# A change to a kernel

A Trainium2 kernel in Tile for eight cores. Each change is traced through the code before it is run; then its result is given, and at the end why.

## The inputs

From the reference program:

~~~python
D_MODEL = 2048
BATCH = 1
SEQ = 256
DEPTH = 1
DA_HEADS = 8
DA_HEAD_DIM = 64
DA_V_DIM = 2 * DA_HEAD_DIM
NSA_HEADS = 16
NSA_KV_GROUPS = 4
NSA_HEADS_PER_GROUP = NSA_HEADS // NSA_KV_GROUPS
NSA_HEAD_DIM = 64
CMP_BLOCK = 32
CMP_STRIDE = 16
CMP_HIDDEN = 256
SLC_BLOCK = 64
SLC_TOPK = 16
N_LOCAL_BLOCKS = 2
WINDOW = 512
Q_BLOCK = 128
REL_BUCKETS = 32
REL_MAX_DIST = 128
REL_HEADS = DA_HEADS + NSA_HEADS
PEER_HEADS = 8
PEER_NKEYS = 128
PEER_EXPERTS = PEER_NKEYS * PEER_NKEYS
PEER_KEY_DIM = 128
PEER_TOPK = 16
PEER_CHUNK = 128
DN_ALPHA = (2 * DEPTH) ** 0.25
DN_BETA = (8 * DEPTH) ** -0.25
LN_EPS = 1e-5
NEG = -1e30
FORCE_SCORE = 1e4
DA_QK_W = DA_HEADS * 2 * DA_HEAD_DIM
DA_V_W = DA_HEADS * DA_V_DIM
NSA_Q_W = NSA_HEADS * NSA_HEAD_DIM
NSA_KV_W = NSA_KV_GROUPS * NSA_HEAD_DIM
NSA_GATE_W = 3 * NSA_HEADS
IN_SIZES = (DA_QK_W, DA_QK_W, DA_V_W, NSA_Q_W, NSA_KV_W, NSA_KV_W, NSA_KV_W, NSA_KV_W, NSA_KV_W, NSA_KV_W, NSA_GATE_W, D_MODEL, D_MODEL)
~~~

The reference program's inputs, by name, type and shape, before any split over the cores:

~~~text
x: bfloat16 [1, 256, 2048]
w_in: bfloat16 [1, 2048, 9776]
da_lam_q: bfloat16 [1, 2, 64]
da_lam_k: bfloat16 [1, 2, 64]
da_subln_g: bfloat16 [1, 128]
cmp_pe_k: bfloat16 [1, 32, 64]
cmp_w1_k: bfloat16 [1, 2048, 256]
cmp_w2_k: bfloat16 [1, 256, 64]
cmp_pe_v: bfloat16 [1, 32, 64]
cmp_w1_v: bfloat16 [1, 2048, 256]
cmp_w2_v: bfloat16 [1, 256, 64]
w_branch_da: bfloat16 [1, 1024, 2048]
w_branch_nsa: bfloat16 [1, 1024, 2048]
w_out: bfloat16 [1, 2048, 2048]
ln1_g: bfloat16 [1, 2048]
ln1_b: bfloat16 [1, 2048]
peer_wq: bfloat16 [1, 2048, 1024]
peer_subkey1: bfloat16 [1, 128, 64]
peer_subkey2: bfloat16 [1, 128, 64]
peer_u: bfloat16 [1, 16384, 2048]
peer_v: bfloat16 [1, 16384, 2048]
ln2_g: bfloat16 [1, 2048]
ln2_b: bfloat16 [1, 2048]
rel_bias: bfloat16 [32, 24]
~~~

## The kernel

This version passes the check below. Parts that the changes do not touch are left out, as marked.

~~~python
import numpy as np
import concourse.bass as bass
from concourse import mybir
BF = mybir.dt.bfloat16
F32 = mybir.dt.float32
U32 = mybir.dt.uint32
AF = mybir.ActivationFunctionType
ALU = mybir.AluOpType
AX = mybir.AxisListType
GROUPS = [list(range(8))]
AXES = ("core_a", "core_b", "hbm")
ALPHA = 2.0 ** 0.25
NEG = -1e30
EPS = 1e-5
GC = 2.0 * 0.7978845608028654
def input_shard_spec():
    return {
        "peer_u": (None, AXES, None),
        "peer_v": (None, AXES, None),
        "w_branch_da": (None, None, AXES),
        "w_branch_nsa": (None, None, AXES),
        "w_out": (None, None, AXES),
        "peer_wq": (None, None, AXES),
    }
def _buckets():
    dist = np.arange(256)
    n = dist.astype(np.float32)
    nf = np.maximum(n, np.float32(1))
    large = 16 + (
        np.log(nf / np.float32(16)) / np.float32(np.log(8.0)) * np.float32(16)
    ).astype(np.int32)
    large = np.minimum(large, 31)
    return np.where(dist < 16, dist, large)
def _consts():
# ... lines 35 to 41 left out
    for qt in range(2):
# ... lines 43 to 52 left out
    for j in range(383):
        d = 255 - j
        if d >= 0:
            m[bk[d], j] = 1.0
        else:
            m[32, j] = 1.0
    return c.astype(bf), m.astype(bf)
def kernel(tc, ins, outs):
    nc = tc.nc
    V, S, P, T, Q = nc.vector, nc.scalar, nc.gpsimd, nc.tensor, nc.sync
    pid = nc.partition_id()
    pidh = pid // 2
    cst_np, m_np = _consts()
    cst_d = nc.inline_tensor(cst_np, name="cst_tab")
    m_d = nc.inline_tensor(m_np, name="bkt_tab")
    w_in = ins["w_in"][0]
    with tc.sbuf_pool(name="keep", bufs=1) as kp, tc.sbuf_pool(name="ring", bufs=1) as rg:
        NA, NU = 10, 16
        def col(w, c0, n):
            return w[:, bass.ds(c0, n)].rearrange("(k p) c -> p k c", p=128)
        def slot(shape):
            return rg.tile(shape, BF, name="ra", bufs=NA)
        def big(shape):
            return rg.tile(shape, BF, name="big", bufs=5)
        cst = kp.tile([128, 768], BF, name="cst")
        ident = cst[:, 0:128]
        anti = cst[:, 128:256]
        iota = cst[:, 256:384]
        bk = kp.tile([33, 384], BF, name="bk")
        tab = kp.tile([33, 3], BF, name="tab")
        V.memset(tab[32:33, :], NEG)
        xT = big([128, 16, 256])
        oT = kp.tile([128, 2, 256], BF, name="oT")
        sg = kp.tile([128, 4, 256], BF, name="sg")
        ones = kp.tile([128, 1], BF, name="ones")
        V.memset(ones[:], 1.0)
        avg8 = kp.tile([8, 128], F32, name="avg8")
        V.memset(avg8[:], 1.0 / 2048.0)
        idf = kp.tile([128, 128], F32, name="idf")
        epst = kp.tile([128, 1], F32, name="epst")
        V.memset(epst[:], EPS)
        one = kp.tile([128, 1], F32, name="one")
        V.memset(one[:], 1.0)
        psum = tc.psum_pool(name="psf", bufs=1)
        pq = psum.__enter__()
        class PS:
            NB = {"acc": 2, "log": 2, "wtp": 1, "tp": 1, "ut": 2}
            def tile(self, shape, dt, name):
                return pq.tile(shape, dt, name=name, bufs=self.NB[name])
        pp = PS()
        front = tc.sbuf_pool(name="front", bufs=1)
        fp = front.__enter__()
        S.preload_act_table_set("natural_log_exp_and_others")
        ET = mybir.EngineType
        xn = [slot([128, 2048]) for _ in range(2)]
        lqk = fp.tile([128, 2, 2, 64], BF, name="lqk")
        subg = fp.tile([128, 1], BF, name="subg")
        pen = fp.tile([32, 2, 64], BF, name="pen")
        ldm = tc.manual_schedule(engines={ET.Pool, ET.SP})
        ldm.__enter__()
        warm = fp.tile([128, 512], BF, name="warm")
        V.memset(warm[:], 0.0)
        tabf = fp.tile([32, 24], BF, name="tabf")
        Q.dma_start(out=tabf[:], in_=ins["rel_bias"][:, :])
        S.dma_start(out=bk[:], in_=m_d[:, :])
        S.dma_start(out=xn[1][:], in_=ins["x"][0][128:256, :])
        Q.dma_start(out=cst[:], in_=cst_d[:, :])
        Q.dma_start(out=xn[0][:], in_=ins["x"][0][0:128, :])
        pv = nc.vector.partition_id()
        V.tensor_copy(tab[0:32, 0:1], tabf[:, bass.ds(pv, 1)])
        V.tensor_copy(tab[0:32, 1:3], tabf[:, bass.ds(pv * 2 + 8, 2)])
        bps = pp.tile([3, 384], F32, name="acc")
        T.matmul(bps[:], lhsT=tab[:], rhs=bk[:], start=True, stop=True)
        bsb = fp.tile([3, 384], BF, name="bsb")
        V.tensor_copy(bsb[:], bps[:])
        def keep_warm(ps, n):
            for _ in range(n):
                T.matmul(ps, lhsT=warm[:, 0:ps.shape[0]], rhs=warm[:, 0:ps.shape[1]], start=True, stop=True)
        wps = pp.tile([128, 512], F32, name="acc")
        keep_warm(wps[:], 8)
        vecd = nc.dram_tensor("biasvec", [3, 384], BF, kind="Internal")
        Q.dma_start(out=vecd[:, :], in_=bsb[:])
        V.tensor_copy(idf[:], ident)
        trev = fp.tile([128, 3, 256], BF, name="trev")
        P.dma_start(out=pen[:, 0, :], in_=ins["cmp_pe_k"][0])
        P.dma_start(out=pen[:, 1, :], in_=ins["cmp_pe_v"][0])
        def col_load(out, c0, n):
            Q.dma_start(out=out, in_=col(w_in, c0, n))
        def wl(parts):
            t = slot([128, 16, 128])
            o = 0
            for c0, n in parts:
                col_load(t[:, :, o:o + n], c0, n)
                o += n
            return t
        def kvoff(kind):
            return pidh * 64 + (4096 + 256 * kind)
        w1 = []
        def w1_load():
            l8 = len(w1)
            t = slot([128, 8, 256])
            for i, nm in enumerate(("cmp_w1_k", "cmp_w1_v")):
                Q.dma_start(out=t[64 * i:64 * i + 64],
                            in_=ins[nm][0][l8 * 512:l8 * 512 + 512, :].rearrange("(l d) c -> d l c", d=64))
            w1.append(t)
        wqn = wl([(pid * 128 + 3072, 128)])
        Q.dma_start(out=trev[:], in_=bass.AP(vecd, 0, [[1, 128], [384, 3], [1, 256]]))
        wkk = wl([(kvoff(2), 64), (kvoff(4), 64)])
        wgs = fp.tile([128, 16, 6], BF, name="wgs")
        col_load(wgs[:], pid * 6 + 5632, 6)
        wkv = wl([(kvoff(0), 64), (kvoff(1), 64)])
        w1_load()
        w1_load()
        w1_load()
        w1_load()
        wqd = wl([(pid * 128, 128)])
        wkd = wl([(pid * 128 + 1024, 128)])
        wv = big([128, 16, 256])
        col_load(wv[:, :, 128:192], kvoff(3), 64)
        col_load(wv[:, :, 192:256], kvoff(5), 64)
        col_load(wv[:, :, 0:128], pid * 128 + 2048, 128)
        wmg = [[], []]
        wb = [None, None]
        for b in (1, 0):
            for hk in range(2):
                t = slot([128, 8, 256])
                Q.dma_start(out=t[:], in_=w_in[hk * 1024:hk * 1024 + 1024, bass.ds(pid * 256 + (5680 + 2048 * b), 256)]
                            .rearrange("(k p) c -> p k c", p=128))
                wmg[b].append(t)
        for b in (1, 0):
            nm = ("w_branch_da", "w_branch_nsa")[b]
            wb[b] = kp.tile([128, 8, 256], BF, name=nm + "_s")
            Q.dma_start(out=wb[b][:], in_=ins[nm][0].rearrange("(k p) c -> p k c", p=128))
        uns = []
        bulk = []
        def bulk_load(out, in_, after=None):
            h = out.shape[1] // 2
            for s in (slice(0, h), slice(h, 2 * h)):
                ld = Q.dma_start(out=out[:, s], in_=in_[:, s])
                if after is not None:
                    tc.add_manual_dep(ld.ins, after.ins.name, mybir.DependencyInfo(
                        mybir.DependencyClass.Sync, mybir.DependencyReason.DATA), reason="background load")
                    after = None
                if len(bulk) >= 3:
                    tc.add_manual_dep(ld.ins, bulk[-3].ins.name, mybir.DependencyInfo(
                        mybir.DependencyClass.Sync, mybir.DependencyReason.DATA), reason="background load")
                bulk.append(ld)
        def uload(n):
            for _ in range(n):
                e = len(uns)
                un = slot([128, 2048])
                bulk_load(un[:], ins["peer_u"][0][e * 128:(e + 1) * 128, :])
                uns.append(un)
        uload(3)
        wo = kp.tile([128, 16, 256], BF, name="wo")
        for hk in range(2):
            bulk_load(wo[:, hk * 8:hk * 8 + 8, :],
                      ins["w_out"][0][hk * 1024:hk * 1024 + 1024, :].rearrange("(k p) c -> p k c", p=128))
        uload(7)
        wq = kp.tile([128, 16, 128], BF, name="wq")
        w2k = fp.tile([128, 2, 64], BF, name="w2k")
        P.dma_start(out=w2k[:], in_=ins["cmp_w2_k"][0].rearrange("(k p) d -> p k d", p=128))
        w2v = fp.tile([128, 2, 64], BF, name="w2v")
# ... lines 216 to 219 left out
        sk = kp.tile([128, 2, 64], BF, name="sk")
        P.dma_start(out=sk[:, 0, :], in_=ins["peer_subkey1"][0])
        P.dma_start(out=sk[:, 1, :], in_=ins["peer_subkey2"][0])
        lno = kp.tile([128, 2, 2], BF, name="lno")
        P.dma_start(out=lno[:, 0, :], in_=ins["ln1_g"][0][bass.ds(pid * 256, 256)].rearrange("(k p) -> p k", p=128))
        P.dma_start(out=lno[:, 1, :], in_=ins["ln1_b"][0][bass.ds(pid * 256, 256)].rearrange("(k p) -> p k", p=128))
        ln2 = kp.tile([128, 2, 256], BF, name="ln2")
        for i, nm in enumerate(("ln2_g", "ln2_b")):
            P.dma_start(out=ln2[:, i, :], in_=ins[nm][0].rearrange("(q o c) -> q o c", q=8, o=1).to_broadcast([8, 16, 256]))
        subgf = fp.tile([128, 1], F32, name="subgf")
# ... lines 230 to 233 left out
        for tt in range(2):
            for g in range(2):
                tp = pp.tile([128, 8, 128], BF, name="log")
                for k in range(8):
                    kk_ = g * 8 + k
                    T.transpose(tp[:, k, :], xn[tt][:, kk_ * 128:(kk_ + 1) * 128], ident)
                if g == 0:
                    V.tensor_copy(xT[:, g * 8:g * 8 + 8, tt * 128:(tt + 1) * 128], tp[:])
                else:
                    S.copy(xT[:, g * 8:g * 8 + 8, tt * 128:(tt + 1) * 128], tp[:])
        def projT(lhs, w=0):
            ps = pp.tile([128, 256], F32, name="acc")
            keep_warm(ps[:], w)
            for k in range(16):
                T.matmul(ps[:], lhsT=lhs(k), rhs=xT[:, k, :], start=(k == 0), stop=(k == 15))
            return ps
        def diag(scal, nm):
            d = fp.tile([128, 128], BF, name=nm)
            V.tensor_scalar(out=d[:], in0=ident, scalar1=scal, scalar2=None, op0=ALU.mult)
            return d
        def softmax(ls, nm):
            mxn = fp.tile([128, 2], F32, name="mx" + nm)
            pr = fp.tile([128, 2, 256], BF, name="pr" + nm)
            sm = fp.tile([128, 2], F32, name="sm" + nm)
            for m in range(2):
                nk = ls[m].shape[-1]
                V.tensor_reduce(out=mxn[:, m:m + 1], in_=ls[m], axis=AX.X, op=ALU.max, negate=True)
                S.activation(out=pr[:, m, 0:nk], in_=ls[m], func=AF.Exp,
                             bias=mxn[:, m:m + 1], accum_out=sm[:, m:m + 1])
            return pr, sm
        def logits(nk, qs, q, k, m, tr, tag, w=0):
            lm = pp.tile([128, 256], F32, name=tag)
            keep_warm(lm[:], w)
            T.matmul(lm[:, 0:nk], lhsT=q[64 * m:64 * m + 64, qs], rhs=k[64 * m:64 * m + 64, 0:nk],
                     start=True, stop=False)
            T.matmul(lm[:, 0:nk], lhsT=anti, rhs=trev[:, tr, 256 - nk:256], start=False, stop=True)
            return lm[:, 0:nk]
        def qsl(qt):
            return slice(qt * 128, qt * 128 + 128)
        nlam = fp.tile([128, 1], F32, name="nlam")
        qd = fp.tile([128, 256], BF, name="qd")
        kd = fp.tile([128, 256], BF, name="kd")
        qnf = fp.tile([128, 256], F32, name="qnf")
        qn = fp.tile([128, 256], BF, name="qn")
        qsw = fp.tile([128, 256], BF, name="qsw")
        kk = fp.tile([128, 256], BF, name="kk")
        vn = fp.tile([128, 2, 256], BF, name="vn")
        gsg = fp.tile([128, 2, 6], F32, name="gsg")
        kB = fp.tile([128, 272], BF, name="kB")
        kA = fp.tile([128, 256], BF, name="kA")
        def proj_v(c0):
            for tt in range(2):
                ps = pp.tile([128, 512], F32, name="ut" if c0 else "acc")
                if tt == 0 and c0:
                    keep_warm(ps[:], 3)
                ps = ps[:, 0:128]
                for k in range(16):
                    T.matmul(ps, lhsT=xT[:, k, tt * 128:(tt + 1) * 128], rhs=wv[:, k, c0:c0 + 128],
                             start=(k == 0), stop=(k == 15))
                if tt == 0 and c0 == 0:
                    V.tensor_copy(vn[:, tt, c0:c0 + 128], ps)
                else:
                    S.copy(vn[:, tt, c0:c0 + 128], ps)
        def lam():
            lpr = fp.tile([128, 2, 64], F32, name="lpr")
            V.tensor_tensor(out=lpr[:], in0=lqk[:, 0], in1=lqk[:, 1], op=ALU.mult)
            lsm = fp.tile([128, 2], F32, name="lsm")
            V.tensor_reduce(out=lsm[:], in_=lpr[:], axis=AX.X, op=ALU.add)
            S.activation(out=lsm[:], in_=lsm[:], func=AF.Exp)
            V.tensor_tensor(out=nlam[:], in0=lsm[:, 1:2], in1=lsm[:, 0:1], op=ALU.subtract)
            V.tensor_scalar(out=nlam[:], in0=nlam[:], scalar1=-0.2, scalar2=None, op0=ALU.add)
        def da(qt):
            nkb = qt + 1
            nk = 128 * nkb
            qs = qsl(qt)
            pr, rs = softmax([logits(nk, qs, qd, kd, m, 0, ("log", "acc")[qt]) for m in range(2)], f"d{qt}")
            yield
            V.reciprocal(rs[:], rs[:])
            w2_ = fp.tile([128, 1], F32, name=f"w2_{qt}")
            V.tensor_tensor(out=w2_[:], in0=rs[:, 1:2], in1=nlam[:], op=ALU.mult)
            d0 = diag(rs[:, 0:1], f"d0{qt}")
            d1 = diag(w2_[:], f"d1{qt}")
            wt_ps = pp.tile([128, 2, 128], F32, name="wtp")
            for kb in range(nkb):
                T.matmul(wt_ps[:, kb, :], lhsT=pr[:, 0, kb * 128:kb * 128 + 128], rhs=d0[:], start=True, stop=False)
                T.matmul(wt_ps[:, kb, :], lhsT=pr[:, 1, kb * 128:kb * 128 + 128], rhs=d1[:], start=False, stop=True)
            wt = fp.tile([128, 2, 128], BF, name=f"wt{qt}")
            V.tensor_copy(wt[:, 0:nkb, :], wt_ps[:, 0:nkb, :])
            yield
            o_ps = pp.tile([128, 128], F32, name="tp")
            for kb in range(nkb):
                T.matmul(o_ps[:], lhsT=wt[:, kb, :], rhs=vn[:, kb, 0:128], start=(kb == 0), stop=(kb == nkb - 1))
            junk = fp.tile([128, 128], BF, name="junk")
            ssq = fp.tile([128, 1], F32, name=f"ssq{qt}")
# ... lines 328 to 330 left out
            on = fp.tile([128, 128], BF, name=f"on{qt}")
            V.tensor_scalar(out=on[:], in0=o_ps[:], scalar1=ssq[:], scalar2=0.8, op0=ALU.mult, op1=ALU.mult)
            yield
            ot_ps = pp.tile([128, 128], BF, name="wtp")
            T.transpose(ot_ps[:], on[:], ident)
            V.tensor_scalar(out=oT[:, 0, qs], in0=ot_ps[:], scalar1=subgf[:], scalar2=None, op0=ALU.mult)
            yield
        cm = {}
        def cmp():
            hp = fp.tile([16, 2, 256], F32, name="hp")
            pss = [pp.tile([16, 256], F32, name="ut") for _ in range(2)]
            for l in range(32):
                src = kA if l < 16 else kB
                for i in range(2):
                    T.matmul(pss[i][:], lhsT=src[64 * i:64 * i + 64, l:l + 241:16],
                             rhs=w1[l // 8][64 * i:64 * i + 64, l % 8, :], start=(l == 0), stop=(l == 31))
                if l % 8 == 7:
                    yield
            V.tensor_copy(hp[:, 0, :], pss[0][:])
            S.copy(hp[:, 1, :], pss[1][:])
            yield
            hpw = pp.tile([128, 512], F32, name="tp")
            keep_warm(hpw[:], 3)
            hps = hpw[:, 0:64].rearrange("p (a b) -> p a b", a=4)
            for i in range(2):
                for j in range(2):
                    T.matmul(hps[:, i * 2 + j, 0:15], lhsT=hp[:, i, j * 128:(j + 1) * 128], rhs=sel16[:, 0:15],
                             start=True, stop=True)
            hx = fp.tile([128, 4, 15], F32, name="hx")
            V.tensor_copy(hx[:], hps[:, :, 0:15])
            hu = fp.tile([128, 4, 15], F32, name="hu")
            V.tensor_tensor(out=hu[:], in0=hx[:], in1=hx[:], op=ALU.mult)
            V.tensor_scalar(out=hu[:], in0=hu[:], scalar1=0.044715, scalar2=1.0, op0=ALU.mult, op1=ALU.add)
            V.tensor_tensor(out=hu[:], in0=hu[:], in1=hx[:], op=ALU.mult)
# ... lines 365 to 369 left out
            hTk = fp.tile([128, 2, 15], F32, name="hTk")
            V.tensor_tensor(out=hTk[:], in0=hu[:, 0:2], in1=hx[:, 0:2], op=ALU.mult)
            hTv = fp.tile([128, 2, 15], BF, name="hTv")
            V.tensor_tensor(out=hTv[:], in0=hu[:, 2:4], in1=hx[:, 2:4], op=ALU.mult)
            yield
            kps = pp.tile([128, 16], F32, name="tp")
# ... lines 376 to 378 left out
            kcc = fp.tile([128, 16], F32, name="kcc")
            V.tensor_copy(kcc[:, 0:15], kps[:, 0:15])
            vps = pp.tile([15, 64], F32, name="wtp")
            for j in range(2):
                T.matmul(vps[:], lhsT=hTv[:, j, :], rhs=w2v[:, j, :], start=(j == 0), stop=(j == 1))
            vcc = fp.tile([15, 64], BF, name="vcc")
# ... lines 385 to 387 left out
            lcps = [pp.tile([128, 2, 16], F32, name="ut") for _ in range(2)]
            for qt in range(2):
                for i in range(2):
                    T.matmul(lcps[i][:, qt, 0:15], lhsT=qnf[64 * i:64 * i + 64, qsl(qt)],
                             rhs=kcc[64 * i:64 * i + 64, 0:15], start=True, stop=True)
            lcs = fp.tile([128, 2, 2, 15], F32, name="lcs")
# ... lines 394 to 396 left out
            cmx = fp.tile([128, 4], F32, name="cmx")
# ... lines 398 to 402 left out
            pcb = fp.tile([128, 4, 16], BF, name="pcb")
# ... lines 404 to 407 left out
            csm = fp.tile([128, 4], F32, name="csm")
# ... lines 409 to 415 left out
            cps = pp.tile([16, 4, 128], F32, name="wtp")
            for g in range(4):
                T.matmul(cps[0:15, g, :], lhsT=pcb[:, g, 0:15], rhs=dcs[g][:], start=True, stop=True)
            pct = fp.tile([16, 4, 128], BF, name="pct")
            S.copy(pct[0:15], cps[0:15])
            cm["p"] = pct
            yield
        pts = [fp.tile([128, 2, 2, 2, 128], BF, name=f"pt{qt}") for qt in range(2)]
        def nsa(qt, i):
            nkb = qt + 1
            nk = 128 * nkb
            pr, rs = softmax([logits(nk, qsl(qt), qn if b == i else qsw, kk, b, 1 + i, ("log", "acc")[i], 4 - 4 * min(qt + i + b, 1)) for b in range(2)], f"n{i}{qt}")
            yield
            V.reciprocal(rs[:], rs[:])
            V.tensor_tensor(out=rs[:], in0=rs[:], in1=gsg[:, qt, 3 * i + 1:3 * i + 3], op=ALU.mult)
            p_ps = pp.tile([128, 2, 2, 128], F32, name="wtp" if i == 0 else "tp")
            keep_warm(p_ps[:].rearrange("p a b c -> p (a b c)"), (4, 1)[qt] if i == 0 else 1)
            for b in range(2):
                db = diag(rs[:, b:b + 1], f"db{i}{b}")
                for kb in range(nkb):
                    T.matmul(p_ps[:, b, kb, :], lhsT=pr[:, b, kb * 128:kb * 128 + 128], rhs=db[:],
                             start=True, stop=True)
            if i == 0:
                V.tensor_copy(pts[qt][:, i, :, 0:nkb, :], p_ps[:, :, 0:nkb, :])
            else:
                S.copy(pts[qt][:, i, :, 0:nkb, :], p_ps[:, :, 0:nkb, :])
            yield
        def nsa_out(qt):
            nkb = qt + 1
            on_ps = pp.tile([128, 128], F32, name="ut")
            for i in range(2):
                oo = on_ps[64 * i:64 * i + 64, :]
                for b in range(2):
                    for kb in range(nkb):
                        T.matmul(oo, lhsT=vn[:, kb, 128 + 64 * b:192 + 64 * b], rhs=pts[qt][:, i, b, kb, :],
                                 start=(b == 0 and kb == 0), stop=False)
                T.matmul(oo, lhsT=cm["v"][:], rhs=cm["p"][0:15, 2 * qt + i, :], start=False, stop=True)
            if qt == 0:
                V.tensor_copy(oT[:, 1, qsl(qt)], on_ps[:])
            else:
                S.copy(oT[:, 1, qsl(qt)], on_ps[:])
        gps = {}
        def gate_mm(b, jt, q):
            if q == 0:
                gps[b, jt] = pp.tile([128, 256], F32, name="log")
            for k in range(4 * q, 4 * q + 4):
                T.matmul(gps[b, jt][:], lhsT=wmg[b][k // 8][:, k % 8, jt * 128:jt * 128 + 128], rhs=xT[:, k, :],
                         start=(k == 0), stop=(k == 15))
        sges = {}
        def gate_cl(b, jt):
            sges[b, jt] = fp.tile([128, 256], F32, name="sge", bufs=4)
            V.tensor_scalar(out=sges[b, jt][:], in0=gps[b, jt][:], scalar1=-80.0, scalar2=None, op0=ALU.max)
        def gate_ev(b, jt):
            sge = sges[b, jt]
            S.activation(out=sge[:], in_=sge[:], func=AF.Exp, scale=-1.0)
            S.activation(out=sge[:], in_=sge[:], func=AF.Ln, bias=one[:])
            S.activation(out=sg[:, b * 2 + jt, :], in_=sge[:], func=AF.Exp, scale=-1.0)
        def allgather(dst, src, repeat, **kw):
            with tc.collective(replica_groups=GROUPS, shared_outs=[dst], sems=1) as cc:
                (sem,) = cc.sems
                inc = cc.remote_dma_broadcast_einops(dst, src, remote_sem=sem, repeat=repeat, **kw)
                cc.wait_inc(sem, inc, acquire=[dst])
        def alltoall(dst, src, rearrange, **kw):
            with tc.collective(replica_groups=GROUPS, shared_outs=[dst], sems=1) as cc:
                (sem,) = cc.sems
                inc = cc.remote_dma_broadcast_einops(dst, src, remote_sem=sem, rearrange=rearrange, **kw)
                cc.wait_inc(sem, inc, acquire=[dst])
        sel16 = fp.tile([16, 16], F32, name="sel16")
        V.tensor_copy(sel16[:], cst[0:16, 464:480])
        w2kf = fp.tile([128, 2, 2, 64], F32, name="w2kf")
        P.tensor_copy(out=w2kf[:, :, 0, :], in_=w2k[:])
        P.tensor_copy(out=w2kf[:, :, 1, :], in_=w2k[:])
        da0, da1, cg = da(0), da(1), cmp()
        n = [[nsa(qt, i) for i in range(2)] for qt in range(2)]
        oall = big([128, 2, 8, 256])
        ps = projT(lambda k: wqn[:, k, :])
        S.activation(out=qn[:], in_=ps[:], func=AF.Copy, scale=0.125)
        V.tensor_scalar(out=qnf[:], in0=ps[:], scalar1=0.125, scalar2=None, op0=ALU.mult)
        ps = pp.tile([128, 256], F32, name="acc")
        keep_warm(ps[:], 4)
        T.matmul(ps[:], lhsT=cst[:, 512:640], rhs=qn[:], start=True, stop=True)
        V.tensor_copy(qsw[:], ps[:])
        pps = pp.tile([128, 32], BF, name="tp")
        T.transpose(pps[:], pen[:].rearrange("p a d -> p (a d)"), ident[0:32, 0:32])
        V.tensor_copy(kA[:, 240:256], pps[:, 0:16])
        V.tensor_copy(kB[:, 256:272], pps[:, 16:32])
        ps = projT(lambda k: wkk[:, k, :], 9)
        S.copy(kk[:], ps[:])
        next(n[0][0])
        ps = pp.tile([128, 2, 8], F32, name="acc")
        for tt in range(2):
            for k in range(16):
                T.matmul(ps[:, tt, 0:6], lhsT=xT[:, k, tt * 128:(tt + 1) * 128], rhs=wgs[:, k, :],
                         start=(k == 0), stop=(k == 15))
        V.tensor_scalar(out=gsg[:], in0=ps[:, :, 0:6], scalar1=-80.0, scalar2=None, op0=ALU.max)
        S.activation(out=gsg[:], in_=gsg[:], func=AF.Exp, scale=-1.0)
        V.tensor_scalar(out=gsg[:], in0=gsg[:], scalar1=1.0, scalar2=None, op0=ALU.add)
        V.reciprocal(gsg[:], gsg[:])
        next(n[0][1])
        ps = projT(lambda k: wkv[:, k, :], 6)
        V.tensor_copy(kB[:, 0:256], ps[:])
        S.copy(kA[:, 0:240], ps[:, 0:240])
        next(n[0][0])
        lam()
        next(n[1][0])
        next(cg)
        next(n[0][1])
        next(n[1][1])
        next(cg)
        next(n[1][0])
        next(cg)
        next(n[1][1])
        next(cg)
        next(cg)
        ps = projT(lambda k: wqd[:, k, :])
        V.tensor_scalar(out=qd[:], in0=ps[:], scalar1=0.125, scalar2=None, op0=ALU.mult)
        next(cg)
        ps = projT(lambda k: wkd[:, k, :])
        S.copy(kd[:], ps[:])
        next(cg)
        next(da0)
        next(cg)
        next(da1)
        next(cg)
        next(da0)
        proj_v(128)
        next(cg)
        next(da1)
        proj_v(0)
        next(cg)
        next(da0)
        nsa_out(0)
        nsa_out(1)
        next(da1)
        gate_mm(1, 0, 0)
        next(da0)
        gate_mm(1, 0, 1)
        gate_mm(1, 0, 2)
        next(da1)
        with tc.collective(replica_groups=GROUPS, shared_outs=[oall[:]], sems=2) as cc:
            inc = [cc.remote_dma_broadcast_einops(oall[:, b], oT[:, b, :], remote_sem=cc.sems[b],
                                                  repeat="R p f -> S p R f") for b in (1, 0)]
            for b in (1, 0):
                cc.wait_inc(cc.sems[b], inc[1 - b], acquire=[oall[:, b]])
        gate_mm(1, 0, 3)
        gate_cl(1, 0)
        gate_ev(1, 0)
        for q in range(4):
            gate_mm(1, 1, q)
        gate_cl(1, 1)
        gate_ev(1, 1)
        for q in range(4):
            gate_mm(0, 0, q)
        gate_cl(0, 0)
        gate_ev(0, 0)
        bps2 = [pp.tile([128, 2, 256], F32, name="acc") for _ in range(2)]
        def branch(jt, b):
            for c in range(8):
                T.matmul(bps2[jt][:, b, :], lhsT=wb[b][:, c, jt * 128:jt * 128 + 128], rhs=oall[:, b, c, :],
                         start=(c == 0), stop=(c == 7))
        for q in range(4):
            gate_mm(0, 1, q)
        gate_cl(0, 1)
        gate_ev(0, 1)
        branch(0, 1)
        branch(1, 1)
        front.__exit__(None, None, None)
        mid = tc.sbuf_pool(name="mid", bufs=1, reuse_waits="tile")
        mp = mid.__enter__()
        uload(4)
        bulk_load(wq[:], ins["peer_wq"][0].rearrange("(k p) c -> p k c", p=128))
        uload(2)
        def f2():
            return mp.tile([128, 2, 256], F32, name="f2", bufs=4)
        uTs = []
        def ut(n, both=True, names=("ut",)):
            for _ in range(n):
                e, g = len(uTs) // 2, len(uTs) % 2
                if g == 0:
                    uT = rg.tile([128, 16, 128], BF, name="uT", bufs=NU)
                else:
                    uT = uTs[-1]
                tp = pp.tile([128, 8, 128], BF, name=names[len(uTs) % len(names)])
                for k in range(8):
                    T.transpose(tp[:, k, :], uns[e][:, (g * 8 + k) * 128:(g * 8 + k + 1) * 128], ident)
                if both and g == 0:
                    V.tensor_copy(uT[:, 0:8, :], tp[:])
                else:
                    S.copy(uT[:, g * 8:g * 8 + 8, :], tp[:])
                uTs.append(uT)
        mx = mp.tile([128, 2, 256], BF, name="mx")
        mall = big([128, 8, 2, 256])
        t0 = mp.tile([128, 2, 256], F32, name="t0")
        for jt in range(2):
            V.tensor_tensor(out=t0[:, jt, :], in0=bps2[jt][:, 1, :], in1=sg[:, 2 + jt, :], op=ALU.mult)
        for jt in range(2):
            branch(jt, 0)
            t1 = mp.tile([128, 256], F32, name="t1")
            V.tensor_tensor(out=t1[:], in0=bps2[jt][:, 0, :], in1=sg[:, jt, :], op=ALU.mult)
            V.tensor_tensor(out=mx[:, jt, :], in0=t0[:, jt, :], in1=t1[:], op=ALU.add)
        with tc.collective(replica_groups=GROUPS, shared_outs=[mall[:]], sems=2) as cc:
            inc = [cc.remote_dma_broadcast_einops(mall[:, :, b, :], mx[:, b, :], remote_sem=cc.sems[b],
# ... lines 618 to 620 left out
        lnof = kp.tile([128, 2, 2], F32, name="lnof")
        V.tensor_copy(lnof[:], lno[:])
        xo = f2()
        V.tensor_scalar(out=xo[:], in0=xT[:, bass.ds(pv * 2, 2), :], scalar1=ALPHA, scalar2=None, op0=ALU.mult)
        ut(8, names=("ut", "log"))
        zz = mp.tile([128, 2, 2, 256], BF, name="zz")
        zf = f2()
        zps = [pp.tile([128, 256], F32, name="acc") for _ in range(2)]
        sps = pp.tile([1, 512], F32, name="tp")
        for kb in range(2):
            for jt in range(2):
                for k in range(8):
                    T.matmul(zps[jt][:], lhsT=wo[:, 2 * k + kb, jt * 128:jt * 128 + 128], rhs=mall[:, k, kb, :],
                             start=(kb == 0 and k == 0), stop=(kb == 1 and k == 7))
        for jt in range(2):
            V.tensor_tensor(out=zf[:, jt, :], in0=xo[:, jt, :], in1=zps[jt][:], op=ALU.add)
            S.activation(out=zz[:, jt, 1, :], in_=zf[:, jt, :], func=AF.Square)
            V.tensor_copy(zz[:, jt, 0, :], zf[:, jt, :])
        for jt in range(2):
            T.matmul(sps[:], lhsT=ones[:], rhs=zz[:, jt].rearrange("p a t -> p (a t)"), start=(jt == 0), stop=(jt == 1))
        st = mp.tile([1, 512], F32, name="st")
        V.tensor_copy(st[:], sps[:])
        sall = mp.tile([8, 512], F32, name="sall")
        allgather(sall[:], st[:], "R p f -> S (R p) f")
        ut(4, names=("ut", "log"))
        bps = pp.tile([128, 2, 256], F32, name="acc")
        T.matmul(bps[:].rearrange("p a t -> p (a t)"), lhsT=avg8[:], rhs=sall[:], start=True, stop=True)
        var = mp.tile([128, 256], F32, name="var")
        S.activation(out=var[:], in_=bps[:, 0, :], func=AF.Square)
        V.tensor_tensor(out=var[:], in0=bps[:, 1, :], in1=var[:], op=ALU.subtract)
        S.activation(out=var[:], in_=var[:], func=AF.Ln, bias=epst[:])
        S.activation(out=var[:], in_=var[:], func=AF.Exp, scale=-0.5)
        V.tensor_tensor(out=zf[:], in0=zf[:], in1=bps[:, 0:1, :].to_broadcast([128, 2, 256]), op=ALU.subtract)
        hb = mp.tile([128, 2, 256], BF, name="hb")
        hT = big([128, 16, 256])
        for b in range(2):
            V.tensor_tensor(out=zf[:, b, :], in0=zf[:, b, :], in1=var[:], op=ALU.mult)
            if b == 0:
                S.activation(out=hb[:, b, :], in_=zf[:, b, :], func=AF.Identity, scale=lnof[:, 0, b:b + 1],
                             bias=lnof[:, 1, b:b + 1])
            else:
                V.tensor_scalar(out=hb[:, b, :], in0=zf[:, b, :], scalar1=lnof[:, 0, b:b + 1],
                                scalar2=lnof[:, 1, b:b + 1], op0=ALU.mult, op1=ALU.add)
        allgather(hT[:].rearrange("p (r b) f -> p r b f", b=2), hb[:], "R p b f -> S p R b f")
        skp = pp.tile([128, 128], BF, name="tp")
        T.transpose(skp[:], sk[:].rearrange("p a d -> p (a d)"), ident)
        skT = mp.tile([128, 128], BF, name="skT")
        V.tensor_copy(skT[:], skp[:])
        ut(12, names=("ut", "log"))
        ga = big([128, 16, 256])
        aps = {}
        def um(e, k0=0, k1=16):
            if e % 2 == 0 and k0 == 0:
                aps[e // 2] = pp.tile([128, 2, 256], F32, name=("log", "log", "wtp", "ut", "ut")[e // 2 % 5])
            ps = aps[e // 2]
            for k in range(k0, k1):
                T.matmul(ps[:, e % 2, :], lhsT=uTs[2 * e][:, k, :], rhs=hT[:, k, :], start=(k == 0), stop=(k == 15))
        def gelu(p):
            S.activation(out=ga[:, 2 * p:2 * p + 2, :], in_=aps[p][:], func=AF.Gelu_apprx_tanh)
        qps = pp.tile([128, 256], F32, name="acc")
        for k in range(16):
            T.matmul(qps[:], lhsT=wq[:, k, :], rhs=hT[:, k, :], start=(k == 0), stop=(k == 15))
        qh = mp.tile([128, 256], BF, name="qh")
        qhc = V.tensor_copy(qh[:], qps[:])
        um(0, 0, 5)
        sc = mp.tile([128, 4, 128], F32, name="f2", bufs=4)
        for hf in range(2):
            scp = pp.tile([128, 2, 128], F32, name="acc")
# ... lines 689 to 693 left out
        sc2 = mp.tile([128, 4, 128], F32, name="f2", bufs=4)
        tv = mp.tile([128, 4, 16], F32, name="tv")
        ti = mp.tile([128, 4, 16], U32, name="ti")
        def top16(jobs):
            for vals, vals2, ov, oi in jobs:
                V.max(out=ov[:, 0:8], in_=vals)
            for vals, vals2, ov, oi in jobs:
                V.match_replace(out=vals2, in_to_replace=ov[:, 0:8], in_values=vals, imm_value=-3e38)
            for vals, vals2, ov, oi in jobs:
                V.max(out=ov[:, 8:16], in_=vals2)
            for vals, vals2, ov, oi in jobs:
                V.max_index(out=oi[:, 0:8], in_max=ov[:, 0:8], in_values=vals)
            for vals, vals2, ov, oi in jobs:
                V.max_index(out=oi[:, 8:16], in_max=ov[:, 8:16], in_values=vals2)
# ... lines 708 to 710 left out
        for tt in range(2):
# ... lines 712 to 714 left out
        cv = mp.tile([128, 2, 16], F32, name="cv")
        ci = mp.tile([128, 2, 16], U32, name="ci")
        top16([(cand[:, tt, :], cand2[:, tt, :], cv[:, tt, :], ci[:, tt, :]) for tt in range(2)])
        ncm = mp.tile([128, 2], F32, name="ncm")
        V.tensor_scalar(out=ncm[:], in0=cv[:, :, 0], scalar1=-1.0, scalar2=None, op0=ALU.mult)
        tif = mp.tile([128, 4, 16], F32, name="tif")
        V.tensor_copy(tif[:], ti[:])
        cab = mp.tile([128, 2, 2, 16], U32, name="cab")
        V.tensor_scalar(out=cab[:, 0], in0=ci[:], scalar1=4, scalar2=None, op0=ALU.logical_shift_right)
        V.tensor_scalar(out=cab[:, 1], in0=ci[:], scalar1=15, scalar2=None, op0=ALU.bitwise_and)
        cabf = mp.tile([128, 2, 2, 16], F32, name="cabf")
        V.tensor_copy(cabf[:], cab[:])
        it16 = cst[:, 448:464]
        rt = mp.tile([128, 2, 3, 16], BF, name="rt")
        for hf in range(2):
            eq = mp.tile([128, 2, 16, 16], F32, name="f2", bufs=4)
# ... lines 731 to 738 left out
        um(1)
        ut(2, False)
        um(2)
        ut(2, False)
        um(3)
        ut(2, False)
        um(4)
        ut(2, False)
        um(5)
        ge = mp.tile([128, 2, 16], F32, name="ge")
        gs = mp.tile([128, 2], F32, name="gs")
        for tt in range(2):
# ... lines 751 to 753 left out
        V.tensor_tensor(out=rt[:, :, 2, :], in0=ge[:], in1=gs[:].unsqueeze(2).to_broadcast([128, 2, 16]), op=ALU.mult)
# ... lines 755 to 758 left out
        rtT = mp.tile([48, 8, 2, 16], BF, name="rtT")
        rps = pp.tile([48, 2, 128], BF, name="tp")
        for tt in range(2):
            T.transpose(rps[:, tt, :], rt[:, tt].rearrange("p c k -> p (c k)"), ident)
        V.tensor_copy(rtT[:].rearrange("p s a t -> p a s t"), rps[:].rearrange("p a (s t) -> p a s t", s=8))
        rD = mp.tile([128, 3, 32], BF, name="rD")
# ... lines 765 to 768 left out
        rf = mp.tile([128, 3, 32], F32, name="rf")
# ... lines 770 to 772 left out
        def gbuild(q4):
            a, q2 = q4 // 4, q4 % 4
            gp = pp.tile([128, 4, 128], F32, name="acc")
            for j in range(4):
                t = q4 * 4 + j
                oa = mp.tile([128, 128], BF, name="oa", bufs=6)
                ob = mp.tile([128, 128], BF, name="ob", bufs=6)
# ... lines 780 to 787 left out
        def gmul(a):
            for e4 in range(4):
                o = ga[:, 4 * e4:4 * e4 + 4, 128 * a:128 * a + 128].rearrange("p e (r t) -> p e r t", r=8)
                V.tensor_tensor(out=o, in0=o, in1=Grbuf[:, a, :, 4 * e4:4 * e4 + 4, :].rearrange("p r e t -> p e r t"),
                                op=ALU.mult)
        for e in range(8, 16):
            um(e)
            if e % 2 == 1 and e < 15:
                gelu(e // 2)
            gbuild(e - 8)
# ... lines 798 to 800 left out
        blk = mp.tile([128, 128], F32, name="blk")
# ... lines 802 to 804 left out
        for e in range(16):
            vt = slot([128, 2048]) if e < NA else rg.tile([128, 2048], BF, name="uT", bufs=NU)
            bulk_load(vt[:], ins["peer_v"][0][e * 128:(e + 1) * 128, :],
                      qhc if e == 0 else None)
            vts.append(vt)
        pbc = tc.psum_pool(name="psb", bufs=1, reuse_waits="tile")
        pb = pbc.__enter__()
        def expert_out(tt, e0, e1, cs=(0, 1, 2, 3)):
            for e in range(e0, e1):
                for c in cs:
                    T.matmul(yps[tt][c][:], lhsT=ga[:, e, tt * 128:tt * 128 + 128],
                             rhs=vts[e][:, c * 512:(c + 1) * 512], start=(e == 0), stop=(e == 15))
        yo = [mp.tile([128, 256], BF, name=f"yo{tt}") for tt in range(2)]
        ybs = [rg.tile([128, 2048], BF, name="uT", bufs=NU) for _ in range(2)]
        def evac(tt, cs):
            for c in cs:
                if c % 2 == 0:
                    V.tensor_copy(ybs[tt][:, c * 512:(c + 1) * 512], yps[tt][c][:])
                elif c == 3 and len(cs) == 1:
                    V.tensor_copy(ybs[tt][:, 1536:1792], yps[tt][3][:, 0:256])
                    S.copy(ybs[tt][:, 1792:2048], yps[tt][3][:, 256:512])
                else:
                    S.copy(ybs[tt][:, c * 512:(c + 1) * 512], yps[tt][c][:])
        def reduce(tt, parts):
            yb = ybs[tt]
            with tc.collective(replica_groups=GROUPS, shared_outs=[yo[tt][parts[0][0] * 32:parts[-1][-1] * 32 + 32, :]],
# ... lines 831 to 833 left out
                for n_, cs in enumerate(parts):
                    src = yb[:, cs[0] * 512:cs[-1] * 512 + 512]
                    dst = yo[tt][cs[0] * 32:cs[-1] * 32 + 32, :]
                    inc = cc.remote_dma_broadcast_einops(dst, src, remote_sem=cc.sems[n_],
                                                         reduce="R (S t) (q c) -> S (q t) c", op=ALU.add,
                                                         sizes={"q": 2 * len(cs), "S": 8})
                    waits.append((cc.sems[n_], inc, dst, src))
                for s_, inc, dst, src in waits:
                    cc.wait_inc(s_, inc, acquire=[dst], acquire_for_writing=[src])
        def norm(tt):
            y = mp.tile([128, 256], F32, name=f"y{tt}")
            sts = mp.tile([128, 2], F32, name=f"sts{tt}")
            jk = mp.tile([128, 256], BF, name="jk")
# ... lines 847 to 849 left out
            mps = pb.tile([128, 2], F32, name=f"y{tt}0")
            T.matmul(mps[:], lhsT=blk[:], rhs=sts[:], start=True, stop=True)
            mm = mp.tile([128, 2], F32, name=f"mm{tt}")
            V.tensor_copy(mm[:], mps[:])
            vr = mp.tile([128, 1], F32, name=f"vr{tt}")
# ... lines 855 to 860 left out
            yf = mp.tile([128, 256], BF, name=f"yf{tt}")
            V.scalar_tensor_tensor(out=yf[:], in0=y[:], scalar=vr[:], in1=ln2[:, 1, :], op0=ALU.mult, op1=ALU.add)
            yall = [rg.tile([128, 1024], BF, name="uT", bufs=NU) for _ in range(2)]
# ... lines 864 to 871 left out
        yps = [[pb.tile([128, 512], F32, name=f"y0{c}") for c in range(4)]]
        expert_out(0, 0, 6)
        hres = f2()
        hq = mp.tile([128, 16, 2, 48], BF, name="hq")
        P.memset(hq[:], 0.0)
        hps2 = pb.tile([128, 2, 256], F32, name="y10")
        V.tensor_copy(hq[:, :, :, 16:32],
                      hT[:].rearrange("p k (a t) -> p k a t", a=2)[:, :, :, bass.ds(pv * 16, 16)])
        for tt in range(2):
            for qh in range(4):
# ... lines 882 to 889 left out
        yps.append([pb.tile([128, 512], F32, name=f"y1{c}") for c in range(4)])
# ... lines 891 to 906 left out
~~~

## The check

Each version is built for the chip and then run in the instruction-level simulator with its race detector on. The run must end, and the outputs must be finite and agree with the reference within bounds. A version can fail by a data race, a semaphore race, a deadlock, NaN or inf, wrong values, a read of memory that it has not written, or a refusal by the build. The simulator fills memory that was never written with NaN and refuses most reads of bytes that still belong to an earlier tile. Tile gives a tile its slot at its first write; tiles of one tag take their slots in the order in which the code first writes them, while other ready work may be reordered; a deadlock over slots is found when the kernel is built.

## Change 1, to the kernel above

~~~diff
--- before.py
+++ after.py
@@ -82,6 +82,7 @@
         tab = kp.tile([33, 3], BF, name="tab")
         V.memset(tab[32:33, :], NEG)
         xT = big([128, 16, 256])
+        V.memset(xT[:, 0, 0:2], 0.0)
         oT = kp.tile([128, 2, 256], BF, name="oT")
         sg = kp.tile([128, 4, 256], BF, name="sg")
         ones = kp.tile([128, 1], BF, name="ones")
@@ -96,8 +97,12 @@
         psum = tc.psum_pool(name="psf", bufs=1)
         pq = psum.__enter__()
         class PS:
-            NB = {"acc": 2, "log": 2, "wtp": 1, "tp": 1, "ut": 2}
+            NB = {"acc": 1, "gt": 1, "log": 2, "wtp": 1, "tp": 1, "ut": 2}
+            turn = None
             def tile(self, shape, dt, name):
+                if name == "acc" and self.turn is not None:
+                    name = ("acc", "gt")[self.turn]
+                    self.turn = 1 - self.turn
                 return pq.tile(shape, dt, name=name, bufs=self.NB[name])
         pp = PS()
         front = tc.sbuf_pool(name="front", bufs=1)
@@ -161,24 +166,24 @@
         wgs = fp.tile([128, 16, 6], BF, name="wgs")
         col_load(wgs[:], pid * 6 + 5632, 6)
         wkv = wl([(kvoff(0), 64), (kvoff(1), 64)])
-        w1_load()
-        w1_load()
-        w1_load()
-        w1_load()
+        wmg = [[], []]
+        wb = [None, None]
+        def wmg_load(b):
+            for hk in range(2):
+                t = slot([128, 8, 256])
+                Q.dma_start(out=t[:], in_=w_in[hk * 1024:hk * 1024 + 1024, bass.ds(pid * 256 + (5680 + 2048 * b), 256)]
+                            .rearrange("(k p) c -> p k c", p=128))
+                wmg[b].append(t)
+        wmg_load(1)
+        for _ in range(4):
+            w1_load()
         wqd = wl([(pid * 128, 128)])
         wkd = wl([(pid * 128 + 1024, 128)])
         wv = big([128, 16, 256])
         col_load(wv[:, :, 128:192], kvoff(3), 64)
         col_load(wv[:, :, 192:256], kvoff(5), 64)
+        wmg_load(0)
         col_load(wv[:, :, 0:128], pid * 128 + 2048, 128)
-        wmg = [[], []]
-        wb = [None, None]
-        for b in (1, 0):
-            for hk in range(2):
-                t = slot([128, 8, 256])
-                Q.dma_start(out=t[:], in_=w_in[hk * 1024:hk * 1024 + 1024, bass.ds(pid * 256 + (5680 + 2048 * b), 256)]
-                            .rearrange("(k p) c -> p k c", p=128))
-                wmg[b].append(t)
         for b in (1, 0):
             nm = ("w_branch_da", "w_branch_nsa")[b]
             wb[b] = kp.tile([128, 8, 256], BF, name=nm + "_s")
@@ -284,8 +289,6 @@
         def proj_v(c0):
             for tt in range(2):
                 ps = pp.tile([128, 512], F32, name="ut" if c0 else "acc")
-                if tt == 0 and c0:
-                    keep_warm(ps[:], 3)
                 ps = ps[:, 0:128]
                 for k in range(16):
                     T.matmul(ps, lhsT=xT[:, k, tt * 128:(tt + 1) * 128], rhs=wv[:, k, c0:c0 + 128],
@@ -306,7 +309,7 @@
             nkb = qt + 1
             nk = 128 * nkb
             qs = qsl(qt)
-            pr, rs = softmax([logits(nk, qs, qd, kd, m, 0, ("log", "acc")[qt]) for m in range(2)], f"d{qt}")
+            pr, rs = softmax([logits(nk, qs, qd, kd, m, 0, (("log", "log"), ("acc", "tp"))[qt][m]) for m in range(2)], f"d{qt}")
             yield
             V.reciprocal(rs[:], rs[:])
             w2_ = fp.tile([128, 1], F32, name=f"w2_{qt}")
@@ -350,7 +353,6 @@
             S.copy(hp[:, 1, :], pss[1][:])
             yield
             hpw = pp.tile([128, 512], F32, name="tp")
-            keep_warm(hpw[:], 3)
             hps = hpw[:, 0:64].rearrange("p (a b) -> p a b", a=4)
             for i in range(2):
                 for j in range(2):
@@ -424,12 +426,11 @@
         def nsa(qt, i):
             nkb = qt + 1
             nk = 128 * nkb
-            pr, rs = softmax([logits(nk, qsl(qt), qn if b == i else qsw, kk, b, 1 + i, ("log", "acc")[i], 4 - 4 * min(qt + i + b, 1)) for b in range(2)], f"n{i}{qt}")
+            pr, rs = softmax([logits(nk, qsl(qt), qn if b == i else qsw, kk, b, 1 + i, (("log", "log"), ("acc", "tp"))[i][b], 4 - 4 * min(qt + i + b, 1)) for b in range(2)], f"n{i}{qt}")
             yield
             V.reciprocal(rs[:], rs[:])
             V.tensor_tensor(out=rs[:], in0=rs[:], in1=gsg[:, qt, 3 * i + 1:3 * i + 3], op=ALU.mult)
             p_ps = pp.tile([128, 2, 2, 128], F32, name="wtp" if i == 0 else "tp")
-            keep_warm(p_ps[:].rearrange("p a b c -> p (a b c)"), (4, 1)[qt] if i == 0 else 1)
             for b in range(2):
                 db = diag(rs[:, b:b + 1], f"db{i}{b}")
                 for kb in range(nkb):
@@ -457,7 +458,7 @@
         gps = {}
         def gate_mm(b, jt, q):
             if q == 0:
-                gps[b, jt] = pp.tile([128, 256], F32, name="log")
+                gps[b, jt] = pp.tile([128, 256], F32, name="gt")
             for k in range(4 * q, 4 * q + 4):
                 T.matmul(gps[b, jt][:], lhsT=wmg[b][k // 8][:, k % 8, jt * 128:jt * 128 + 128], rhs=xT[:, k, :],
                          start=(k == 0), stop=(k == 15))
@@ -499,7 +500,7 @@
         T.transpose(pps[:], pen[:].rearrange("p a d -> p (a d)"), ident[0:32, 0:32])
         V.tensor_copy(kA[:, 240:256], pps[:, 0:16])
         V.tensor_copy(kB[:, 256:272], pps[:, 16:32])
-        ps = projT(lambda k: wkk[:, k, :], 9)
+        ps = projT(lambda k: wkk[:, k, :], 6)
         S.copy(kk[:], ps[:])
         next(n[0][0])
         ps = pp.tile([128, 2, 8], F32, name="acc")
@@ -512,71 +513,78 @@
         V.tensor_scalar(out=gsg[:], in0=gsg[:], scalar1=1.0, scalar2=None, op0=ALU.add)
         V.reciprocal(gsg[:], gsg[:])
         next(n[0][1])
-        ps = projT(lambda k: wkv[:, k, :], 6)
+        ps = projT(lambda k: wkv[:, k, :], 4)
         V.tensor_copy(kB[:, 0:256], ps[:])
         S.copy(kA[:, 0:240], ps[:, 0:240])
+        gate_mm(1, 0, 0)
         next(n[0][0])
-        lam()
         next(n[1][0])
-        next(cg)
+        gate_mm(1, 0, 1)
         next(n[0][1])
         next(n[1][1])
-        next(cg)
+        lam()
+        next(cg)
+        gate_mm(1, 0, 2)
         next(n[1][0])
         next(cg)
         next(n[1][1])
-        next(cg)
-        next(cg)
+        gate_mm(1, 0, 3)
+        gate_cl(1, 0)
+        next(cg)
+        gate_ev(1, 0)
+        next(cg)
+        gate_mm(1, 1, 0)
+        next(cg)
+        gate_mm(1, 1, 1)
+        next(cg)
+        gate_mm(1, 1, 2)
         ps = projT(lambda k: wqd[:, k, :])
         V.tensor_scalar(out=qd[:], in0=ps[:], scalar1=0.125, scalar2=None, op0=ALU.mult)
         next(cg)
+        next(cg)
+        gate_mm(1, 1, 3)
+        next(cg)
         ps = projT(lambda k: wkd[:, k, :])
+        gate_cl(1, 1)
         S.copy(kd[:], ps[:])
-        next(cg)
         next(da0)
         next(cg)
         next(da1)
+        gate_ev(1, 1)
+        proj_v(128)
         next(cg)
         next(da0)
-        proj_v(128)
-        next(cg)
+        gate_mm(0, 0, 0)
         next(da1)
-        proj_v(0)
-        next(cg)
-        next(da0)
+        gate_mm(0, 0, 1)
         nsa_out(0)
         nsa_out(1)
+        gate_mm(0, 0, 2)
+        gate_mm(0, 0, 3)
+        gate_cl(0, 0)
+        proj_v(0)
+        next(da0)
+        gate_mm(0, 1, 0)
         next(da1)
-        gate_mm(1, 0, 0)
+        gate_mm(0, 1, 1)
         next(da0)
-        gate_mm(1, 0, 1)
-        gate_mm(1, 0, 2)
         next(da1)
         with tc.collective(replica_groups=GROUPS, shared_outs=[oall[:]], sems=2) as cc:
             inc = [cc.remote_dma_broadcast_einops(oall[:, b], oT[:, b, :], remote_sem=cc.sems[b],
                                                   repeat="R p f -> S p R f") for b in (1, 0)]
             for b in (1, 0):
                 cc.wait_inc(cc.sems[b], inc[1 - b], acquire=[oall[:, b]])
-        gate_mm(1, 0, 3)
-        gate_cl(1, 0)
-        gate_ev(1, 0)
-        for q in range(4):
-            gate_mm(1, 1, q)
-        gate_cl(1, 1)
-        gate_ev(1, 1)
-        for q in range(4):
-            gate_mm(0, 0, q)
-        gate_cl(0, 0)
         gate_ev(0, 0)
+        gate_mm(0, 1, 2)
+        gate_mm(0, 1, 3)
+        gate_cl(0, 1)
+        gate_ev(0, 1)
+        PS.turn = 0
         bps2 = [pp.tile([128, 2, 256], F32, name="acc") for _ in range(2)]
         def branch(jt, b):
             for c in range(8):
                 T.matmul(bps2[jt][:, b, :], lhsT=wb[b][:, c, jt * 128:jt * 128 + 128], rhs=oall[:, b, c, :],
                          start=(c == 0), stop=(c == 7))
-        for q in range(4):
-            gate_mm(0, 1, q)
-        gate_cl(0, 1)
-        gate_ev(0, 1)
         branch(0, 1)
         branch(1, 1)
         front.__exit__(None, None, None)
~~~

### Trace

1. Hunks in order.
   - `xT` (tag `big`) gets `V.memset(xT[:, 0, 0:2], 0.0)`.
   - `PS.NB` splits `acc` from 2 banks to `acc` 1 plus `gt` 1, with a `turn` switch.
   - The SP load order changes over tag `ra`: `wmg_load(1)` precedes `w1`, and `wmg_load(0)` falls between parts of the `wv` load.
   - `keep_warm` is removed from `proj_v(128)`, `hpw` and `p_ps`, and cut from 9 to 6 and from 6 to 4 in `projT`.
   - `da(1)` and `nsa(qt,1)` logits go to `("acc", "tp")`.
   - `gate_mm` moves from `log` to `gt`.
   - The interleaving of `next(...)`, gates, `proj_v` and `lam` is rewritten, and `PS.turn = 0` precedes `bps2`.

2. Memset. Does it hold anything wrong? It writes 2 bf16 columns of SBUF on VectorE, which is legal. `V.tensor_copy(xT[:, g * 8:...])` with g=0, tt=0 later overwrites columns 0:128 of k=0 on the same engine, and Tile records the write-after-write. Every column of `xT` is still written by the four transposes' copies. It makes `xT` the first `big` tile written. The order stays `xT`, `wv`, `oall`, `mall`, `hT`, `ga`: five slots, with the sixth tile written long after the last `wv` reader, `proj_v(0)`.

3. PSUM space. Old banks are 2+2+1+1+2=8; new banks are 1+1+2+1+1+2=8. The largest `acc` or `gt` tile is [128,512] F32 or [128,2,256] F32, 2048 bytes, one bank. It fits exactly.

4. Does one `acc` bank starve anybody before `turn` is set? The test is whether each `acc` tile's last reader comes before the next one's first write in code order.
   - `bps` is read by `bsb`; then `wps` is never read; then the `wqn` projection is read by the `qn` and `qnf` writers.
   - The swap product is read by `qsw`; `wkk` by `S.copy(kk...)`; the gate tile by `gsg`.
   - `n[0][1]` b=0 is read by its softmax inside the same `next`; then `wkv` by `kB` and `kA`.
   - `n[1][1]` b=0, `wqd`, `wkd` and `da1` m=0 are each read before the next. `proj_v(0)` tt=0 is copied before tt=1 is allocated.

   No two are live at once, so no wait points forward.

5. Same test for `tp`, one bank. `pps` is read by `kA`/`kB` copies. `n[0][1]` b=1 is read by Exp in its first step. The second step's `p_ps` is read by `S.copy(pts...)`. `n[1][1]` repeats both, after `n[0][1]` has ended. `hpw` is allocated in cmp step 6 and read by `hx` there; `kps` is read by `kcc`. `da1` m=1 now comes between cmp calls 10 and 11. Parts of cmp are left out, but no printed `tp` tile remains live after `kcc`. `o_ps` of `da0` and `da1` follow, each consumed before its yield. No cycle shows.

6. `gt`, one bank. `gps[1,0]` begins at `gate_mm(1, 0, 0)` and ends at `gate_cl(1, 0)`, before `gate_mm(1, 1, 0)`. `gps[1,1]` ends at `gate_cl(1, 1)`, before `gate_mm(0, 0, 0)`. `gps[0,0]` ends at `gate_cl(0, 0)`, before `gate_mm(0, 1, 0)`. `gps[0,1]` ends at `gate_cl(0, 1)`, before `PS.turn = 0`. Each group runs k=0..15 with `start=(k == 0)` alone in its bank. The Trainium skill says a second `first_mm` in one bank and quadrant would clear an open group's bits; interleaved matmuls here go to other tags and so other banks, so the partial sums survive.

7. `turn`. The class attribute 0 is read through `self`; the first assignment makes an instance attribute 1. `bps2[0]` becomes `acc` and `bps2[1]` becomes `gt`; `zps` takes `acc`, `gt`; `bps` `acc`; `qps` `gt`; the two `scp` `acc`, `gt`; then `gp` alternates. Could strict alternation block where two shared slots would not? Only if a tile two places back is still live. `bps2` readers precede `zps`; `zps` readers precede `bps`; `bps` is last read by the `zf` subtract before `qps`. `gbuild`'s tail is left out, but each `gp` belongs to one call. No conflict is printed.

8. Tag `ra`, ten slots. First writes are two `xn`, `wqn`, `wkk`, `wkv`, `wmg[1]` twice and `w1[0..2]`: that is ten. `w1[3]` and `wqd` wait for the `xn` transposes. `wkd` can take `wqn`'s slot, and `wmg[0]` those of `wkk` and `wkv`. Does SP block something PE needs to free these? `wqn`, `wkk`, `wkv` and `trev` are all queued earlier on SP, and `projT` of `wkv` precedes the first gate. The next loads, `wv[:, :, 0:128]` and `wb`, lie behind `wmg_load(0)` and are first needed by `proj_v(0)` and `branch`. The ten `uns` tiles then take all slots, including those of `wmg[0]`. Their readers end at `gate_mm(0, 1, 3)`, which needs only `wmg[0]` and `xT`, not the collective. No cycle.

9. Generator counts. Old `next(cg)` calls: 11. New: one after `lam()`, one after `next(n[1][0])`, one after `gate_cl(1, 0)`, one after `gate_ev(1, 0)`, one after `gate_mm(1, 1, 0)`, one after `gate_mm(1, 1, 1)`, two after `qd`, one after `gate_mm(1, 1, 3)`, one after `next(da0)`, one after `proj_v(128)`: 11. `da0` and `da1` get 4 each; each `nsa` gets 2. No StopIteration and no missing stage.

10. Moved reads.
    - `nlam` is written by `lam()` before either second `da` step.
    - cmp step 1 reads `kA`, written in columns 0:240 and 240:256 beforehand.
    - `da` step 3 reads `vn[:, kb, 0:128]`; `proj_v(0)` stands above `next(da0)` number 3.
    - `nsa_out` reads `vn` 128:256 from `proj_v(128)` and `cm`, complete after call 11.
    - `oT[:, 0]` is written by the fourth steps and `oT[:, 1]` by `nsa_out`, all ahead of the collective.

11. `ut` and `wtp`. `pss` is live over calls 1 to 5, and no other `ut` tile is allocated there. `proj_v(128)` moves from between calls 9 and 10 to between 10 and 11, later than before, so `lcps` has only had more time to be read. `wtp` has no `da` use until cmp is done.

12. Do removed warm-ups expose unwritten PSUM? `p_ps` is read as `[:, :, 0:nkb, :]`, exactly what the b and kb loops write, each with `start=True`. `hps[:, :, 0:15]` is written by the four i,j matmuls. `proj_v` reads only 128 columns, all written. These close.

13. `sge` has four buffers for four gates, so `gate_ev(0, 0)` after the collective still reads its own tile; `sg` slices are all written before `t0` and `t1`.

14. Weighing. No step found a fault. The riskiest new access is single-bank `tp` and `acc` shared by logits, cmp and `da1`; the in-step Exp of `softmax`, which reads both tiles before each `yield`, closes it. Left-out cmp lines keep some doubt. The forecast is that the version passes.

Verdict before the run: it passes the check (chance of passing: 84 in 100).

### Result

The version passed the check.

## Why change 1 passed

A near version deadlocked:

~~~text
concourse.bass_interp.DeadlockException: Deadlock detected!
Tile log_287 (needed by I-288, InstMatmult from kernel.py::243) is waiting for a slot of tag 'log' (without tag= or offset=, a tile's tag is its name) of pool 'psf' (bufs=2); all of that tag's slots are held by log_267, log_277.
Tile ra_194 (needed by I-195, InstDMACopy from kernel.py::144) is waiting for a slot of tag 'ra' (without tag= or offset=, a tile's tag is its name) of pool 'ring' (bufs=10); all of that tag's slots are held by ra_131, ra_167, ra_170, ra_175, ra_178, ra_180, ra_182, ra_185, ra_188, ra_191.
If the tiles on a line above must be live at the same time, raise bufs= for their tag or give some of them another tag.
[cut]
~~~

From that version to this one:

~~~diff
--- before.py
+++ after.py
@@ -83,4 +83,5 @@
         V.memset(tab[32:33, :], NEG)
         xT = big([128, 16, 256])
+        V.memset(xT[:, 0, 0:2], 0.0)
         oT = kp.tile([128, 2, 256], BF, name="oT")
         sg = kp.tile([128, 4, 256], BF, name="sg")
~~~

The case turns on two things: tiles of tag `big` get slots in the order in which the code first writes them, and SP's loads stay in program order. The first is the stated Tile rule; the second is read from `tc.manual_schedule(engines={ET.Pool, ET.SP})`, which names SP.

Without `V.memset(xT[:, 0, 0:2], 0.0)`, the first write of `wv` (its `col_load`) stands above that of `xT` (the copies after the transposes). The new load order puts 13 `ra` tiles ahead of `wv`: two `xn`, `wqn`, `wkk`, `wkv`, two `wmg[1]`, four `w1`, `wqd`, `wkd`. There are ten slots. The tt=0 transposes fill both `log` tiles and free `xn[0]`, which serves the 11th tile, `w1[3]`. The 12th, `wqd`, needs `xn[1]`.

The message shows both ends of this: `ra_194` (by its place in the order of ids, `wqd`) waits, and `log_287`, the first tt=1 tile, waits while `log_267` and `log_277` are held. Their release needs the copies into `xT`. `xT` gets its slot of `big` only after `wv`, whose load stands behind that of `wqd` on SP. The printed message names no `big` tile, but the repair bears this link out: its one line changes nothing in this chain except that the first write of `xT` now stands ahead of that of `wv`.

The memset gives `xT` a slot first, so the copies can run. In the earlier passing kernel only 11 `ra` tiles preceded `wv`, and `xn[0]` sufficed.

On a chip. No chip run of this version is shown, and a pass in the simulator leaves that open.

The trace in hindsight. The forecast was right, but the deciding hazard was only half seen. Step 2 noted that the memset "makes `xT` the first `big` tile written" yet did not see that the transposes' copies depend on this.

Step 2 is false in "The order stays `xT`, `wv`": before the memset the code first wrote `wv`, then `xT`, so the order changed.

Step 8 counted ten tiles correctly and saw that `w1[3]` and `wqd` wait for the `xn` transposes. It never followed the transposes through `log` to the `xT` copies, so its "No cycle." rests on an incomplete search, though true here.

Steps 5 and 7 lean on left-out lines of `cmp` and `gbuild`; the pass settles those slot doubts for this build.

To carry over. When loads on an in-order queue are reordered, count the tiles of a ring that precede the first write of each shared-tag tile, and check whether freeing a ring slot needs a tile whose turn in its tag comes after that write.
